# A change to a kernel

A Trainium2 kernel in Tile for eight cores. Each change is traced through the code before it is run; then its result is given, and at the end why.

## The inputs

From the reference program:

~~~python
D_MODEL = 1024
BATCH = 1
SEQ = 1024
DEPTH = 1
GRID_W = 64
CTX_LEN = 256
MIX_WIDTH = D_MODEL
POOL_WIDTH = MIX_WIDTH // 2
N_POOL_GROUPS = 4
POOL_GROUP_DIM = POOL_WIDTH // N_POOL_GROUPS
POOL_WINDOWS = (2, 4, 8, 16)
ATTN_WIDTH = MIX_WIDTH - POOL_WIDTH
N_HEADS = 8
HEAD_DIM = ATTN_WIDTH // N_HEADS
NA_KH = 8
NA_KW = 16
NA_QB = 16
NA_KB = 32
NA_NCB = GRID_W // NA_QB
D_FF = 4 * D_MODEL
N_MOD = 6
EPS = 1e-6
kernel_name = 'hybrid_pool_natten_dit_block'
_drawn_inputs = setup_float32
def setup_float32(seed: int = 0) -> dict:
    key = jax.random.key(0)
    ks = jax.random.split(key, 17)
    D = D_MODEL
    nrm = jax.random.normal
    return {
        'x': nrm(ks[0], (BATCH, SEQ, D), jnp.float32),
        'c': nrm(ks[1], (BATCH, D), jnp.float32),
        'ctx': nrm(ks[2], (BATCH, CTX_LEN, D), jnp.float32),
        'c_ctx': nrm(ks[3], (D,), jnp.float32),
        'w_mod': nrm(ks[4], (DEPTH, D, N_MOD * D), jnp.float32) * (0.5 * D ** -0.5),
        'b_mod': nrm(ks[5], (DEPTH, N_MOD * D), jnp.float32) * 0.02,
        'g_pre_mix': 1.0 + 0.1 * nrm(ks[6], (DEPTH, D), jnp.float32),
        'g_post_mix': 1.0 + 0.1 * nrm(ks[7], (DEPTH, D), jnp.float32),
        'g_pre_mlp': 1.0 + 0.1 * nrm(ks[8], (DEPTH, D), jnp.float32),
        'g_post_mlp': 1.0 + 0.1 * nrm(ks[9], (DEPTH, D), jnp.float32),
        'w_in': nrm(ks[10], (DEPTH, D, POOL_WIDTH + 3 * ATTN_WIDTH), jnp.float32) * D ** -0.5,
        'pool_w': nrm(ks[11], (DEPTH, N_POOL_GROUPS, POOL_GROUP_DIM, POOL_GROUP_DIM), jnp.float32) * POOL_GROUP_DIM ** -0.5,
        'pool_scale': 1.0 + 0.1 * nrm(ks[12], (DEPTH, POOL_WIDTH), jnp.float32),
        'rpb': 0.1 * nrm(ks[13], (DEPTH, N_HEADS, 2 * NA_KH - 1, 2 * NA_KW - 1), jnp.float32),
        'w_out': nrm(ks[14], (DEPTH, MIX_WIDTH, D), jnp.float32) * MIX_WIDTH ** -0.5,
        'w_mlp_in': nrm(ks[15], (DEPTH, D, D_FF), jnp.float32) * D ** -0.5,
        'w_mlp_out': nrm(ks[16], (DEPTH, D_FF, D), jnp.float32) * D_FF ** -0.5,
    }
def setup_float32(seed=0):
    import zlib
    import numpy as np
    out = dict(_drawn_inputs(seed))
    spreads = {}
    factors = {'rpb': 8.0}
    for name, (base, spread) in spreads.items():
        noise = np.random.default_rng([zlib.crc32(name.encode()), seed]).standard_normal(out[name].shape)
        drawn = base * np.exp(spread * noise) if base else spread * noise
        out[name] = __import__('jax').numpy.asarray(drawn.astype(out[name].dtype))
    for name, factor in factors.items():
        out[name] = (out[name] * factor).astype(out[name].dtype)
    return out
def setup_inputs():
    return {k: jnp.asarray(v).astype(jnp.bfloat16) for k, v in setup_float32(0).items()}
~~~

## The kernel

This version passes the check below.

~~~python
from concourse import mybir, bass
from concourse.replica_groups import get_cc_xor_peer_info
import numpy as np
import ml_dtypes
from contextlib import ExitStack
BF = mybir.dt.bfloat16
F32 = mybir.dt.float32
AF = mybir.ActivationFunctionType
OP = mybir.AluOpType
AX = mybir.AxisListType
BFNP = ml_dtypes.bfloat16
G8 = [list(range(8))]
NEG = -1.0e30
DBG = False
def input_shard_spec():
    return {
        "w_mlp_in": (None, None, "hbm"),
        "w_mlp_out": (None, "hbm", None),
        "rpb": (None, ("core_a", "core_b", "hbm"), None, None),
        "ctx": (None, ("core_a", "core_b", "hbm"), None),
    }
def _mask_tables():
    tok = np.arange(1024)
    row, col = tok // 64, tok % 64
    qh = np.zeros((64, 1024), np.float32)
    km = np.zeros((64, 1024), np.float32)
    for r in range(16):
        qh[r] = row == r
        rs = min(max(r - 4, 0), 8)
        km[r] = np.where((row >= rs) & (row < rs + 8), 0.0, NEG)
    grp = [0, 1, 2, 0]
    for n in range(4):
        kc0 = min(max(16 * n - 8, 0), 32)
        for qc in range(16):
            i = 16 + grp[n] * 16 + qc
            qg = 16 * n + qc
            qs = min(max(qg - 8, 0), 48)
            qh[i] += (col == qg)
            inblk = (col >= kc0) & (col < kc0 + 32)
            ok = (col >= qs) & (col < qs + 16)
            km[i] = np.where(inblk, np.where(ok, 0.0, NEG), km[i])
    qh = qh.reshape(64, 2, 8, 4, 16).transpose(0, 1, 3, 4, 2).reshape(64, 1024)
    return np.stack([qh, km]).astype(BFNP)
def _pool_tables():
    out = np.zeros((4, 128, 400), np.float32)
    for g, w in enumerate((2, 4, 8, 16)):
        lo = w // 2
        hi = w - 1 - lo
        B = np.zeros((1024, 1024), np.float32)
        for t in range(1024):
            s, e = max(t - lo, 0), min(t + hi + 1, 1024)
            B[s:e, t] = 1.0 / (e - s)
            B[t, t] -= 1.0
        out[g, :, 0:128] = B[0:128, 0:128]
        out[g, :, 128:256] = B[128:256, 128:256]
        out[g, :, 256:384] = B[896:1024, 896:1024]
        out[g, :, 384:392] = B[0:128, 128:136]
        out[g, :, 392:400] = B[256:384, 248:256]
    return out.astype(BFNP)
def kernel(tc, ins, outs):
    nc = tc.nc
    out = outs[0]
    V, S, P, T, SY = nc.vector, nc.scalar, nc.gpsimd, nc.tensor, nc.sync
    x, win, wmod = ins["x"], ins["w_in"], ins["w_mod"]
    pid = nc.partition_id()
    mask_d = nc.inline_tensor(_mask_tables(), name="mask_d")
    pool_d = nc.inline_tensor(_pool_tables(), name="pool_d")
    id_d = nc.inline_tensor(np.eye(128).astype(BFNP), name="id_d")
    def dbg(name, ap, dt=BF):
        if DBG:
            shp = [int(s) for s in ap.shape]
            d = nc.dram_tensor("dbg_" + name, shp, dt)
            SY.dma_start(out=d.ap() if hasattr(d, "ap") else d[tuple(slice(None) for _ in shp)], in_=ap)
    with tc.sbuf_pool(name="sb", bufs=1) as sb, tc.sbuf_pool(name="wk", bufs=3) as wk, ExitStack() as late_ps:
        ps1 = ExitStack()
        order = ExitStack()
        order.enter_context(tc.manual_schedule(engines={mybir.EngineType.PE, mybir.EngineType.DVE, mybir.EngineType.Activation}))
        pbig = ps1.enter_context(tc.psum_pool(name="pbig", bufs=2))
        psm = ps1.enter_context(tc.psum_pool(name="psm", bufs=4))
        def big(name):
            return pbig.tile([128, 2, 512], F32, name=name, tag="big")
        def sm(shape, dt, name):
            return psm.tile(shape, dt, name=name, tag="sm")
        def gated(i, g):
            if g is not None:
                tc.add_manual_dep(i.ins, g.ins.name, mybir.DependencyInfo(mybir.DependencyClass.Sync, mybir.DependencyReason.DATA), reason="order of the loads")
        ident = sb.tile([128, 128], BF, name="ident")
        crow = sb.tile([16, 128], BF, name="crow")
        xown = sb.tile([128, 1024], BF, name="xown")
        S.dma_start(out=crow[0:8, :], in_=ins["c"].rearrange("o (a p) -> (o a) p", p=128))
        SY.dma_start(out=xown[:], in_=x[0].rearrange("(q r t) d -> r q t d", q=4, r=8, t=32)[bass.ds(pid, 1)])
        S.dma_start(out=crow[8:16, :], in_=ins["c_ctx"].rearrange("(a p) -> a p", p=128))
        S.dma_start(out=ident[:], in_=id_d[:, :])
        wm1 = sb.tile([128, 8, 256], BF, name="wm1")
        SY.dma_start(out=wm1[:], in_=wmod[0, :, bass.ds(pid * 256, 256)].rearrange("(k p) n -> p k n", p=128))
        cown = sb.tile([32, 1024], BF, name="cown")
        SY.dma_start(out=cown[:], in_=ins["ctx"][0])
        vrow = sb.tile([84, 128], BF, name="vrow")
        SY.dma_start(out=vrow[0:48, :], in_=ins["b_mod"].rearrange("o (a p) -> (o a) p", p=128))
        SY.dma_start(out=vrow[48:56, :], in_=ins["g_pre_mix"].rearrange("o (a p) -> (o a) p", p=128))
        Esb = sb.tile([23, 64], BF, name="Esb")
        V.memset(Esb[:], 0.0)
        SY.dma_start(out=Esb[4:19, 16:47], in_=ins["rpb"][0, 0])
        wi = sb.tile([128, 8, 256], BF, name="wi")
        for i, base in enumerate((512, 0, 1024, 1536)):
            SY.dma_start(out=wi[:, :, 64 * i:64 * i + 64],
                         in_=win[0, :, bass.ds(pid * 64 + base, 64)].rearrange("(k p) n -> p k n", p=128))
        Ed = nc.dram_tensor("Ed", [23, 64], BF)
        Td = nc.dram_tensor("Td", [48, 736], BF)
        SY.dma_start(out=Ed[:, :], in_=Esb[:])
        for i, nm in enumerate(("g_post_mix", "g_pre_mlp", "g_post_mlp")):
            SY.dma_start(out=vrow[56 + 8 * i:64 + 8 * i, :], in_=ins[nm].rearrange("o (a p) -> (o a) p", p=128))
        SY.dma_start(out=vrow[80:84, :], in_=ins["pool_scale"].rearrange("o (a p) -> (o a) p", p=128))
        nhalf = sb.tile([128, 1], F32, name="nhalf")
        P.memset(nhalf[:], -0.5)
        epsb = sb.tile([128, 1], F32, name="epsb")
        P.memset(epsb[:], 1e-6)
        warm = sb.tile([128, 1], F32, name="warm")
        S.activation(warm[:], epsb[:], AF.Exp)
        kTc = sb.tile([128, 256], BF, name="kTc")
        P.memset(kTc[64:128, :], 0.0)
        def rstd_of(ss, n, name):
            b_ = sb.tile([n, 2], F32, name=name + "_b")
            V.tensor_scalar(b_[:, 0:1], ss[:, 0:1], 1.0 / 1024, 1e-6, OP.mult, OP.add)
            V.scalar_tensor_tensor(b_[:, 1:2], ss[:, 1:2], 1.0 / 1024, b_[:, 0:1], OP.mult, OP.add)
            rs = sb.tile([n, 1], F32, name=name + "_rs")
            P.tensor_tensor(rs[:], b_[:, 1:2], nhalf[0:n, :], OP.pow)
            return rs
        def sumsq(src, n, name):
            ss = sb.tile([n, 2], F32, name=name + "_ss")
            jk = sb.tile([128, 2, 512], BF, name=name + "_jk", tag="jk")
            S.activation(jk[0:n, 0, :], src[:, 0:512], AF.Square, accum_out=ss[:, 0:1])
            V.scalar_tensor_tensor(jk[0:n, 1, :], src[:, 512:1024], 1.0, src[:, 512:1024], OP.mult, OP.mult, accum_out=ss[:, 1:2])
            return ss
        hot = sb.tile([128, 512], BF, name="hot", tag="yr")
        V.memset(hot[:], 1.0)
        phot = big("phot")
        def heat(n):
            for _ in range(n):
                T.matmul(phot[:, 0, :], lhsT=hot[:, 0:128], rhs=hot[:], start=True, stop=True)
        heat(5)
        pt = sm([128, 16], BF, "p_sil")
        T.transpose(pt[:], crow[:], ident[0:16, 0:16])
        heat(5)
        cf = sb.tile([128, 16], F32, name="cf")
        V.tensor_copy(cf[:], pt[:])
        cneg = sb.tile([128, 16], F32, name="cneg")
        V.tensor_scalar(cneg[:], cf[:], -1.0, 80.0, OP.mult, OP.min)
        cex = sb.tile([128, 16], F32, name="cex")
        S.activation(cex[:], cneg[:], AF.Exp)
        xss = sumsq(xown, 128, "nx")
        rx = rstd_of(xss, 128, "nx")
        V.tensor_scalar(cex[:], cex[:], 1.0, None, OP.add)
        V.reciprocal(cex[:], cex[:])
        sT = sb.tile([128, 2, 8], BF, name="sT")
        V.tensor_tensor(sT[:].rearrange("p a b -> p (a b)"), cex[:], cf[:], OP.mult)
        m1 = sb.tile([128, 4], F32, name="m1")
        m1all = sb.tile([128, 8, 4], F32, name="m1all")
        pm1 = sm([128, 2, 2], F32, "p_m1")
        for j in range(2):
            for k in range(8):
                T.matmul(pm1[:, j, :], lhsT=wm1[:, k, 128 * j:128 * j + 128], rhs=sT[:, :, k], start=(k == 0), stop=(k == 7))
        S.activation(m1[:], pm1[:].rearrange("p a b -> p (a b)"), AF.Copy)
        xn = sb.tile([128, 1024], BF, name="xn", tag="xa")
        V.tensor_scalar(xn[:], xown[:], rx[:, 0:1], None, OP.mult)
        xs = sb.tile([128, 4, 8, 32], BF, name="xs")
        for hf in range(2):
            p = sm([128, 8, 64], BF, "p_x")
            for k in range(8):
                T.transpose(p[:, k, :], xn[64 * hf:64 * hf + 64, 128 * k:128 * k + 128], ident[64 * hf:64 * hf + 64, 64 * hf:64 * hf + 64])
            for s_ in range(2):
                if hf == 0:
                    V.tensor_copy(xs[:, s_, :, :], p[:, :, 32 * s_:32 * s_ + 32])
                else:
                    gx = S.activation(xs[:, 2 + s_, :, :], p[:, :, 32 * s_:32 * s_ + 32], AF.Copy)
        vec = sb.tile([128, 84], F32, name="vec")
        pv = sm([128, 56], BF, "p_v")
        T.transpose(pv[:], vrow[0:56, :], ident[0:56, 0:56])
        V.tensor_copy(vec[:, 0:56], pv[:])
        heat(12)
        css = sumsq(cown, 32, "nc")
        rc = rstd_of(css, 32, "nc")
        xT = sb.tile([128, 4, 8, 8, 32], BF, name="xT", tag="xg")
        cT = sb.tile([128, 8, 8, 32], BF, name="cT")
        cs = sb.tile([128, 8, 32], BF, name="cs")
        qT = sb.tile([128, 1024], BF, name="qT")
        kT = sb.tile([128, 1024], BF, name="kT")
        for t, o in enumerate((15, 7, -1)):
            SY.dma_start(
                out=bass.AP(Td[:, :].tensor, t * 16 * 736, [[32, 23], [736, 16], [1, 32]]),
                in_=bass.AP(Ed[:, :].tensor, 16 + o, [[64, 23], [-1, 16], [1, 32]]))
        gated(SY.dma_start(out=qT[64:128, :], in_=mask_d[0, :, :]), gx)
        gated(SY.dma_start(out=kT[64:128, :], in_=mask_d[1, :, :]), gx)
        bias = sb.tile([128, 2, 3, 384], BF, name="bias")
        for a in range(2):
            for t in range(3):
                SY.dma_start(out=bias[:, a, t, :],
                             in_=bass.AP(Td[:, :].tensor, t * 16 * 736 + (11, 7)[a] * 32,
                                         [[736, 16], [-32, 8], [1, 384]]))
        ptab = sb.tile([128, 400], BF, name="ptab")
        with tc.collective(replica_groups=G8, shared_outs=[m1all[:], xT[:, 0], xT[:, 1], xT[:, 2], xT[:, 3], cT[:]], sems=6) as cc:
            cc.remote_dma_broadcast_einops(m1all[:], m1[:], remote_sem=cc.sems[0], repeat="R p f -> S p R f")
            for q in range(4):
                cc.remote_dma_broadcast_einops(xT[:, q].rearrange("p r k t -> p r (k t)"), xs[:, q].rearrange("p k t -> p (k t)"),
                                               remote_sem=cc.sems[1 + q], repeat="R p f -> S p R f")
            cc.wait_inc(cc.sems[0], 16, acquire=[m1all[:]])
            mm = sb.tile([128, 16, 2], F32, name="mm")
            V.tensor_tensor(mm[:], m1all[:].rearrange("p r (j v) -> p (r j) v", v=2),
                            vec[:, 0:16].rearrange("p (a o) -> p a o", o=1).to_broadcast([128, 16, 2]), OP.add)
            av = sb.tile([128, 8, 2], F32, name="av")
            V.scalar_tensor_tensor(av[:], mm[:, 8:16, :], 1.0,
                                   vec[:, 48:56].rearrange("p (a o) -> p a o", o=1).to_broadcast([128, 8, 2]), OP.add, OP.mult)
            wa = sb.tile([128, 8, 256], BF, name="wa")
            wc = sb.tile([128, 8, 128], BF, name="wc")
            for k in range(8):
                if k % 3 == 2:
                    S.activation(wa[:, k, :], wi[:, k, :], AF.Copy, scale=av[:, k, 0:1])
                else:
                    V.tensor_scalar(wa[:, k, :], wi[:, k, :], av[:, k, 0:1], None, OP.mult)
                if k == 0:
                    shb = sb.tile([128, 8, 2], BF, name="shb")
                    V.tensor_copy(shb[:], mm[:, 0:8, :])
            cn = sb.tile([32, 1024], BF, name="cn")
            V.tensor_scalar(cn[:], cown[:], rc[:, 0:1], None, OP.mult)
            def shifts():
                psh = sm([128, 3], F32, "p_sh")
                for c_, lo, n in ((0, 0, 1), (1, 128, 2)):
                    for k in range(8):
                        T.matmul(psh[:, c_:c_ + n], lhsT=wi[:, k, lo:lo + 128], rhs=shb[:, k, 0:n], start=(k == 0), stop=(k == 7))
                V.tensor_copy(shf[:], psh[:])
            shf = sb.tile([128, 3], F32, name="shf")
            for k in range(8):
                if k % 2:
                    S.activation(wc[:, k, :], wi[:, k, 128:256], AF.Copy, scale=av[:, k, 1:2])
                else:
                    P.tensor_scalar(wc[:, k, :], wi[:, k, 128:256], av[:, k, 1:2], None, OP.mult)
            for q in range(4):
                cc.wait_inc(cc.sems[1 + q], 16, acquire=[xT[:, q]])
            uT = sb.tile([128, 1024], BF, name="uT")
            vn = sb.tile([128, 4, 16, 32], BF, name="vn")
            VU = sb.tile([128, 4, 6, 64], BF, name="VU")
            Vc = sb.tile([128, 2, 64], BF, name="Vc")
            vTc = sb.tile([128, 256], BF, name="vTc")
            pps = {}
            def projB(q, evac=True):
                pB = pps[q] = sm([128, 256], F32, "projB")
                for k in range(8):
                    T.matmul(pB[:], lhsT=wa[:, k, 128:256], rhs=xT[:, q, :, k, :], start=(k == 0), stop=(k == 7))
                if evac:
                    projBe(q)
            def projBe(q):
                pB = pps[q]
                S.activation(kT[0:64, 256 * q:256 * q + 256], pB[0:64, :], AF.Identity, bias=shf[0:64, 1:2])
                pv_ = pB[64:128, :]
                S.activation(vn[64:128, 0::3, 4 * q:4 * q + 4, :], pv_.rearrange("p (r n c) -> p n r c", n=2, c=32), AF.Identity, bias=shf[64:128, 1:2])
                for n in (1, 2):
                    S.activation(vn[64:128, n, 4 * q:4 * q + 4, :], pv_.rearrange("p (r c) -> p r c", c=64)[:, :, 16 * n - 8:16 * n + 24],
                                 AF.Identity, bias=shf[64:128, 1:2])
            def projA(q, evac=True):
                pA = pps["A", q] = sm([128, 256], F32, "projA")
                for k in range(8):
                    T.matmul(pA[:], lhsT=wa[:, k, 0:128], rhs=xT[:, q, :, k, :], start=(k == 0), stop=(k == 7))
                if evac:
                    projAe(q)
            def projAe(q):
                pA = pps["A", q]
                V.tensor_scalar(qT[0:64, :].rearrange("p (a c r) -> p a r c", a=2, r=8)[:, q // 2, 4 * (q % 2):4 * (q % 2) + 4, :],
                                pA[0:64, :].rearrange("p (r c) -> p r c", c=64), shf[0:64, 0:1], 0.125, OP.add, OP.mult)
                V.tensor_scalar(uT[64:128, 256 * q:256 * q + 256], pA[64:128, :], shf[64:128, 0:1], None, OP.add)
            def transV(q):
                p = sm([128, 4, 64], BF, "p_v")
                for n in range(4):
                    T.transpose(p[:, n, :], vn[64:128, n, 4 * q:4 * q + 4, :].rearrange("p a b -> p (a b)"), ident[64:128, 64:128])
                V.tensor_copy(VU[:, q, 0:4], p[:])
            def transU(q):
                p = sm([128, 2, 64], BF, "p_u")
                for b in range(2):
                    T.transpose(p[:, b, :], uT[64:128, 256 * q + 128 * b:256 * q + 128 * b + 128], ident[64:128, 64:128])
                V.tensor_copy(VU[:, q, 4:6], p[:])
            projB(0, False)
            shifts()
            projBe(0)
            projA(0)
            p = sm([128, 8, 32], BF, "p_cx")
            for k in range(8):
                T.transpose(p[:, k, :], cn[:, 128 * k:128 * k + 128], ident[0:32, 0:32])
            V.tensor_copy(cs[:], p[:])
            cc.remote_dma_broadcast_einops(cT[:].rearrange("p r k t -> p r (k t)"), cs[:].rearrange("p k t -> p (k t)"),
                                           remote_sem=cc.sems[5], repeat="R p f -> S p R f")
            cc.wait_inc(cc.sems[5], 16, acquire=[cT[:]])
            projB(1)
            projA(1)
            transV(0)
            transU(0)
            projB(2)
            transV(1)
            transU(1)
        gated(SY.dma_start(out=ptab[:], in_=pool_d[bass.ds(pid // 2, 1), :, :].rearrange("a p n -> p (a n)")), gx)
        wm2 = sb.tile([128, 8, 512], BF, name="wm2", tag="wa8")
        for k in range(4):
            gated(SY.dma_start(out=wm2[:, 2 * k:2 * k + 2, :],
                               in_=wmod[0, 256 * k:256 * k + 256, bass.ds(pid * 512 + 2048, 512)].rearrange("(k p) n -> p k n", p=128)), gx)
        pw = sb.tile([64, 8, 128], BF, name="pw")
        gated(SY.dma_start(out=pw[:], in_=ins["pool_w"][0].rearrange("g (h c) d -> c (g h) d", h=2)), gx)
        wo = sb.tile([128, 8, 1024], BF, name="wo")
        def loadwo(k, g):
            gated(SY.dma_start(out=wo[:, 2 * k:2 * k + 2, :], in_=ins["w_out"][0, 256 * k:256 * k + 256, :].rearrange("(k p) n -> p k n", p=128)), g)
        for k in range(3):
            loadwo(k, gx)
        xres = sb.tile([128, 1024], BF, name="xres")
        xv = x[0].rearrange("(a r n q) d -> a n q r d", a=2, r=8, n=4, q=16)
        pc = sm([128, 256], F32, "p_c")
        for k in range(8):
            T.matmul(pc[:], lhsT=wc[:, k, :], rhs=cT[:, :, k, :], start=(k == 0), stop=(k == 7))
        S.activation(kTc[0:64, :], pc[0:64, :], AF.Identity, bias=shf[0:64, 2:3])
        S.activation(vTc[64:128, :], pc[64:128, :], AF.Identity, bias=shf[64:128, 2:3])
        transV(2)
        def ctxV():
            p = sm([128, 2, 64], BF, "p_vc")
            T.transpose(p[:, 0, :], vTc[64:128, 64:192], ident[64:128, 64:128])
            T.transpose(p[0:64, 1, :], vTc[64:128, 0:64], ident[64:128, 64:128])
            T.transpose(p[64:128, 1, :], vTc[64:128, 192:256], ident[64:128, 64:128])
            V.tensor_copy(Vc[:], p[:])
        send = sb.tile([64, 8, 128], BF, name="send")
        dsend = sb.tile([64, 8, 128], BF, name="dsend")
        def pool_d_(a):
            p = sm([64, 512], F32, "p_d")
            ub = lambda b: VU[:, b // 2, 4 + b % 2, :]
            for bl in range(4):
                b = 4 * a + bl
                t0 = 0 if b == 0 else (256 if b == 7 else 128)
                T.matmul(p[:, 128 * bl:128 * bl + 128], lhsT=ub(b), rhs=ptab[:, t0:t0 + 128], start=True, stop=False)
                if b > 0:
                    T.matmul(p[:, 128 * bl:128 * bl + 8], lhsT=ub(b - 1), rhs=ptab[:, 384:392], start=False, stop=(b == 7))
                if b < 7:
                    T.matmul(p[:, 128 * bl + 120:128 * bl + 128], lhsT=ub(b + 1), rhs=ptab[:, 392:400], start=False, stop=True)
            return V.tensor_copy(dsend[:, 4 * a:4 * a + 4, :].rearrange("p n (q r) -> p n q r", r=8),
                                 p[:].rearrange("p (r n q) -> p n q r", r=8, n=4))
        drecv = sb.tile([64, 8, 128], BF, name="drecv")
        recv = sb.tile([64, 8, 128], BF, name="recv")
        m2 = sb.tile([128, 4], F32, name="m2")
        m2all = sb.tile([128, 8, 4], F32, name="m2all")
        mv = sb.tile([128, 32], F32, name="mv")
        gg = sb.tile([128, 3, 8], BF, name="gg")
        GG = sb.tile([128, 3, 1024], BF, name="GG")
        Gd = nc.dram_tensor("Gd", [24, 128], BF)
        def mod2():
            pv2 = sm([128, 84], BF, "p_v2")
            T.transpose(pv2[:], vrow[:], ident[0:84, 0:84])
            V.tensor_copy(vec[:, 56:84], pv2[:, 56:84])
            pm2 = sm([128, 4], F32, "p_m2")
            for j in range(4):
                for k in range(8):
                    T.matmul(pm2[:, j:j + 1], lhsT=wm2[:, k, 128 * j:128 * j + 128], rhs=sT[:, 0, k:k + 1], start=(k == 0), stop=(k == 7))
            V.tensor_copy(m2[:], pm2[:])
        def exchange():
            with tc.collective(replica_groups=G8, shared_outs=[m2all[:], drecv[:]], sems=2) as cc:
                cc.remote_dma_broadcast_einops(m2all[:], m2[:], remote_sem=cc.sems[0], repeat="R p f -> S p R f")
                cc.remote_dma_broadcast_einops(drecv[:], dsend[:], remote_sem=cc.sems[1], rearrange="R p S f -> S p R f")
                cc.wait_inc(cc.sems[0], 16, acquire=[m2all[:]])
                cc.wait_inc(cc.sems[1], 16, acquire=[drecv[:]])
        PG = []
        def loadG(i, g=None):
            gated(SY.dma_start(out=GG[:, i, :], in_=bass.AP(Gd[:, :].tensor, 1024 * i, [[0, 128], [1, 1024]])), g)
        def gains():
            V.tensor_tensor(mv[:], m2all[:].rearrange("p r j -> p (r j)"), vec[:, 16:48], OP.add)
            V.tensor_tensor(gg[:, 0, :], mv[:, 0:8], vec[:, 56:64], OP.mult)
            V.scalar_tensor_tensor(gg[:, 1, :], mv[:, 16:24], 1.0, vec[:, 64:72], OP.add, OP.mult)
            V.tensor_tensor(gg[:, 2, :], mv[:, 24:32], vec[:, 72:80], OP.mult)
        def gainsT():
            PG.append(sm([24, 128], BF, "p_gg"))
            T.transpose(PG[0][:], gg[:].rearrange("p a b -> p (a b)"), ident[:])
        def gainsD():
            grow = sb.tile([24, 128], BF, name="grow")
            V.tensor_copy(grow[:], PG[0][:])
            SY.dma_start(out=Gd[:, :], in_=grow[:])
            for i in range(2):
                loadG(i)
        gat = xT[:].rearrange("p q r k t -> p (q r k t)").rearrange("p (j h f) -> p j h f", j=8, h=2)
        W1 = sb.tile([128, 8, 8, 256], BF, name="W1")
        W2 = sb.tile([128, 16, 1024], BF, name="W2")
        def loadW1(c_, g):
            gated(SY.dma_start(out=W1[:, c_], in_=ins["w_mlp_in"][0, :, 256 * c_:256 * c_ + 256].rearrange("(k p) n -> p k n", p=128)), g)
        def loadW2(k, g):
            gated(SY.dma_start(out=W2[:, 2 * k:2 * k + 2, :],
                               in_=ins["w_mlp_out"][0, 256 * k:256 * k + 256, :].rearrange("(k p) n -> p k n", p=128)), g)
        qv = qT[:].rearrange("p (a n t) -> p a n t", a=2, n=4)
        kv = kT[:].rearrange("p (r c) -> p r c", c=64)
        KC0 = (0, 8, 24, 32)
        MX = {}
        SC, PR, SU, RI, PTP, PO, OB, PT = {}, {}, {}, {}, {}, {}, {}, {}
        def qk(j):
            a, n = j // 4, j % 4
            t = (0, 1, 1, 2)[n]
            k0 = 4 * a
            lq = qv[:, a, n]
            sc = SC[j] = big("sc")
            kk = lambda r0, r1: kv[:, k0 + r0:k0 + r1, KC0[n]:KC0[n] + 32]
            T.matmul(sc[:, 0, 0:256], lhsT=lq, rhs=kk(0, 8), start=True, stop=False)
            T.matmul(sc[:, 0, 0:256], lhsT=ident[:], rhs=bias[:, a, t, 0:256], start=False, stop=True)
            T.matmul(sc[:, 0, 256:320], lhsT=lq, rhs=kTc[:, 0:64], start=True, stop=True)
            T.matmul(sc[:, 1, 0:128], lhsT=lq, rhs=kk(8, 12), start=True, stop=False)
            T.matmul(sc[:, 1, 0:128], lhsT=ident[:], rhs=bias[:, a, t, 256:384], start=False, stop=True)
            T.matmul(sc[:, 1, 128:320], lhsT=lq, rhs=kTc[:, 64:256], start=True, stop=True)
            if j >= 2:
                for i in range(2 if j >= 4 else 1):
                    T.matmul(sc[:, i, 320:512], lhsT=ident[:], rhs=qT[:, 0:192], start=True, stop=True)
        def maxm(j):
            mx = MX[j] = wk.tile([128, 1], F32, name="mx", tag="mx")
            V.tensor_reduce(mx[:], SC[j][:, :, 0:320], AX.XY, OP.max, negate=True)
        def soft(j):
            mx = MX[j]
            pr = PR[j] = wk.tile([128, 2, 320], BF, name="pr", tag="pr")
            su = SU[j] = wk.tile([128, 1], F32, name="su", tag="su")
            return S.activation(pr[:], SC[j][:, :, 0:320], AF.Exp, bias=mx[:, 0:1], accum_out=su[:, 0:1])
        def ptr(j):
            pr = PR[j]
            ptp = PTP[j] = sm([128, 5, 128], BF, "ptp")
            T.transpose(ptp[:, 0, :], pr[:, 0, 0:128], ident[:])
            T.transpose(ptp[:, 1, :], pr[:, 0, 128:256], ident[:])
            T.transpose(ptp[:, 2, :], pr[:, 1, 0:128], ident[:])
            T.transpose(ptp[:, 3, :], pr[:, 1, 128:256], ident[:])
            T.transpose(ptp[0:64, 4, :], pr[:, 0, 256:320], ident[:])
            T.transpose(ptp[64:128, 4, :], pr[:, 1, 256:320], ident[:])
        def pvm(j):
            a, n = j // 4, j % 4
            pT = PT[j]
            po = PO[j] = sm([128, 64], F32, "p_o")
            vch = [VU[:, a, n, :], VU[:, a + 1, n, :], VU[:, a + 2, n, :], Vc[:, 0, :], Vc[:, 1, :]]
            for i in range(5):
                T.matmul(po[:], lhsT=pT[:, i, :], rhs=vch[i], start=(i == 0), stop=(i == 4))
        def ptc(j):
            pT = PT[j] = wk.tile([128, 5, 128], BF, name="pT", tag="pT")
            V.tensor_copy(pT[:], PTP[j][:])
        def obm(j):
            ob = OB[j] = wk.tile([128, 64], BF, name="ob", tag="ob")
            S.activation(ob[:], PO[j][:], AF.Copy, scale=RI[j][:, 0:1])
        def otr(j):
            pot = sm([64, 128], F32, "p_ot")
            T.matmul(pot[:], lhsT=OB[j][:], rhs=ident[:], start=True, stop=True)
            return S.activation(send[:, j, :], pot[:], AF.Copy)
        def rec(j):
            ri = RI[j] = wk.tile([128, 1], F32, name="ri", tag="ri")
            V.reciprocal(ri[:], SU[j][:])
        mixT = sb.tile([128, 4, 128], BF, name="mixT")
        mixA = sb.tile([128, 4, 128], BF, name="mixA")
        COLS = ((0, 512), (512, 768), (768, 1024))
        pmx = []
        def wo_alloc(i):
            if i < 2:
                t = pbig.tile([128, 512], F32, name="pmx", tag="big")
            else:
                t = sm([128, 512], F32, "pmx")
            pmx.append(t[:, 0:(512, 256, 256)[i]])
        def wo_pool(i, k0, k1):
            for k in range(k0, k1):
                T.matmul(pmx[i], lhsT=mixT[:, k, :], rhs=wo[:, k, COLS[i][0]:COLS[i][1]], start=(k == 0), stop=False)
        def poolmix():
            for g in range(4):
                for h in range(2):
                    T.matmul(py[:, g, :], lhsT=pw[:, 2 * g + h, :], rhs=drecv[:, 2 * g + h, :], start=(h == 0), stop=(h == 1))
            V.tensor_tensor(mixT[:], py[:], vec[:, 80:84].rearrange("p (a o) -> p a o", o=1).to_broadcast([128, 4, 128]), OP.mult)
        for j in range(8):
            qk(j)
            maxm(j)
            if j >= 3:
                otr(j - 3)
            if j >= 2:
                pvm(j - 2)
                obm(j - 2)
            if j == 1:
                ctxV()
                projA(2, False)
            if j == 2:
                projB(3, False)
            if j == 3:
                projA(3, False)
            if j == 5:
                pool_d_(1)
                exchange()
            if j == 6:
                gainsT()
            if j >= 1:
                ptr(j - 1)
                rec(j - 1)
                ptc(j - 1)
            if j == 1:
                projAe(2)
            if j == 3:
                projAe(3)
                mod2()
                transU(2)
            if j == 4:
                transV(3)
                transU(3)
                pool_d_(0)
            if j == 5:
                gains()
            if j == 6:
                gainsD()
            gs = soft(j)
            if j == 2:
                projBe(3)
            if j == 5:
                loadwo(3, gs)
                gated(SY.dma_start(out=xres[:], in_=xv[bass.ds(pid // 4, 1), bass.ds(pid % 4, 1)]), gs)
            if j == 6:
                loadW1(0, gs)
        py = sm([128, 4, 128], F32, "p_y")
        poolmix()
        otr(5)
        pvm(6)
        obm(6)
        ptr(7)
        rec(7)
        ptc(7)
        otr(6)
        wo_alloc(0)
        wo_pool(0, 0, 2)
        pvm(7)
        obm(7)
        wo_pool(0, 2, 4)
        gl = otr(7)
        wo_alloc(1)
        wo_pool(1, 0, 4)
        wo_alloc(2)
        wo_pool(2, 0, 4)
        phot = sm([128, 512], F32, "phot2")
        for _ in range(3):
            T.matmul(phot[:], lhsT=ident[:], rhs=wo[:, 0, 0:512], start=True, stop=True)
        with tc.collective(replica_groups=G8, shared_outs=[recv[:]], sems=1) as cc:
            cc.remote_dma_broadcast_einops(recv[:], send[:], remote_sem=cc.sems[0], rearrange="R p S f -> S p R f")
            cc.wait_inc(cc.sems[0], 16, acquire=[recv[:]])
        rv2 = recv[:].rearrange("p (g h) t -> p h g t", h=2)
        V.tensor_copy(mixA[0:64, :, :], rv2[:, 0])
        gate = V.tensor_copy(mixA[64:128, :, :], rv2[:, 1])
        for c_ in range(1, 5):
            loadW1(c_, gate)
        for i, (lo, hi) in enumerate(COLS):
            for k in range(4):
                T.matmul(pmx[i], lhsT=mixA[:, k, :], rhs=wo[:, 4 + k, lo:hi], start=False, stop=(k == 3))
        warm2 = sb.tile([128, 1], F32, name="warm2")
        tc.add_manual_dep(S.activation(warm2[:], nhalf[:], AF.Sqrt, scale=-1.0).ins, gl.ins.name,
                          mybir.DependencyInfo(mybir.DependencyClass.NoSync, mybir.DependencyReason.DATA), reason="table after the last exp")
        def sd_of(ssb, b_, name):
            sd = sb.tile([128, 1], F32, name=name + "_sd")
            S.activation(sd[:], ssb, AF.Sqrt, scale=1.0 / 1024, bias=b_[:, 0:1])
            return sd
        def b_of(ssa, name):
            b_ = sb.tile([128, 1], F32, name=name + "_b")
            V.tensor_scalar(b_[:], ssa, 1.0 / 1024, 1e-6, OP.mult, OP.add)
            return b_
        def recip(sd, name):
            rs = sb.tile([128, 1], F32, name=name + "_rs")
            V.reciprocal(rs[:], sd[:])
            return rs
        x1 = sb.tile([128, 1024], BF, name="x1")
        h2 = sb.tile([128, 2, 8, 129], BF, name="h2")
        V.tensor_copy(h2[:, 0, :, 128], mv[:, 8:16])
        jk = sb.tile([128, 1024], BF, name="pm_jk", tag="jk")
        jk3 = sb.tile([128, 512], BF, name="pm_jk3")
        sy = sb.tile([128, 3], F32, name="pm_sy")
        s2 = sb.tile([128, 3], F32, name="pm_s2")
        yg = sb.tile([128, 1024], BF, name="pm_yg", tag="t1")
        xa = sb.tile([128, 1024], BF, name="xa", tag="xa")
        bs = sb.tile([128, 4], F32, name="pm_bs")
        C0, C1, C2 = [slice(lo, hi) for lo, hi in COLS]
        for i, c_ in enumerate((C0, C1, C2)):
            S.activation(jk[:, c_], pmx[i], AF.Square, accum_out=sy[:, i:i + 1])
            V.tensor_tensor(yg[:, c_], pmx[i], GG[:, 0, c_], OP.mult)
            if i == 0:
                V.tensor_scalar(bs[:, 0:1], sy[:, 0:1], 1.0 / 1024, 1e-6, OP.mult, OP.add)
            if i == 1:
                V.scalar_tensor_tensor(bs[:, 1:2], sy[:, 1:2], 1.0 / 1024, bs[:, 0:1], OP.mult, OP.add)
        r1 = recip(sd_of(sy[:, 2:3], bs[:, 1:2], "pm"), "pm")
        yr = sb.tile([128, 512], BF, name="pm_yr", tag="yr")
        V.scalar_tensor_tensor(x1[:, C0], yg[:, C0], r1[:, 0:1], xres[:, C0], OP.mult, OP.add)
        for i, c_ in enumerate((C1, C2)):
            S.activation(yr[:, 256 * i:256 * i + 256], yg[:, c_], AF.Copy, scale=r1[:, 0:1])
            V.tensor_tensor(x1[:, c_], yr[:, 256 * i:256 * i + 256], xres[:, c_], OP.add)
        S.activation(jk[:, C0], x1[:, C0], AF.Square, accum_out=s2[:, 0:1])
        P.tensor_tensor(xa[:, C0], x1[:, C0], GG[:, 1, C0], OP.mult)
        V.scalar_tensor_tensor(jk3[:, 0:256], x1[:, C1], 1.0, x1[:, C1], OP.mult, OP.mult, accum_out=s2[:, 1:2])
        S.activation(jk[:, C2], x1[:, C2], AF.Square, accum_out=s2[:, 2:3])
        V.tensor_tensor(xa[:, C1], x1[:, C1], GG[:, 1, C1], OP.mult)
        V.tensor_scalar(bs[:, 2:3], s2[:, 1:2], 1.0 / 1024, 1e-6, OP.mult, OP.add)
        V.scalar_tensor_tensor(bs[:, 3:4], s2[:, 0:1], 1.0 / 1024, bs[:, 2:3], OP.mult, OP.add)
        sd2 = sd_of(s2[:, 2:3], bs[:, 3:4], "n2")
        V.tensor_tensor(xa[:, C2], x1[:, C2], GG[:, 1, C2], OP.mult)
        r2 = recip(sd2, "n2")
        dg = sb.tile([128, 128], BF, name="dg")
        V.tensor_scalar(dg[:], ident[:], r2[:, 0:1], None, OP.mult)
        ph2 = sm([128, 512], F32, "phot3")
        for _ in range(13):
            T.matmul(ph2[:], lhsT=ident[:], rhs=wo[:, 0, 0:512], start=True, stop=True)
        for hf in range(4):
            p = sm([128, 2, 128], F32, "p_h2")
            for k in range(2):
                c0 = 256 * hf + 128 * k
                T.matmul(p[:, k, :], lhsT=xa[:, c0:c0 + 128], rhs=dg[:], start=True, stop=True)
            if hf % 2 == 0:
                S.activation(h2[:, 0, 2 * hf:2 * hf + 2, 0:128], p[:], AF.Copy)
            else:
                V.tensor_copy(h2[:, 0, 2 * hf:2 * hf + 2, 0:128], p[:])
        order.close()
        ps1.close()
        pz = late_ps.enter_context(tc.psum_pool(name="pz", bufs=8, reuse_waits="tile"))
        def z(shape, dt, name):
            return pz.tile(shape, dt, name=name, tag="z")
        def pair(cc, dst, src, sem):
            for arm in tc.SwitchCoreId([mybir.EngineType.Pool], n=128):
                p = get_cc_xor_peer_info(arm.logical, 1)
                cc.remote_dma(dst, src, remote_sem=sem, pid=p.peer_pid, routing_id=p.peer_routing_id, dma_engine_mask=p.peer_dma_mask)
        ypr = sb.tile([128, 1024], BF, name="ypr")
        ysd = sb.tile([128, 1024], BF, name="ysd")
        fin = sb.tile([128, 2, 512], BF, name="fin")
        with tc.collective(replica_groups=G8, shared_outs=[h2[:, 1], ypr[:], xT[:]], sems=16) as cc:
            pair(cc, h2[:, 1].rearrange("p a b -> p (a b)"), h2[:, 0].rearrange("p a b -> p (a b)"), cc.sems[0])
            cc.wait_inc(cc.sems[0], 16, acquire=[h2[:, 1]])
            act = sb.tile([128, 16, 2, 128], BF, name="act", tag="wa8")
            NOWN = 4
            gtile = sb.tile([128, 1], BF, name="gtile")
            gw = V.tensor_copy(gtile[:], h2[:, 1, 0, 0:1])
            for c_ in range(5, 8):
                loadW1(c_, gw)
            loadG(2, gw)
            for k in range(8):
                loadW2(k, gw)
            def mlp1(m, lo, hi):
                w = lambda k: W1[:, m // 2, k, 128 * (m % 2):128 * (m % 2) + 128]
                ph = z([128, 2, 129], F32, "p_h")
                for k in range(8):
                    T.matmul(ph[:, 0:hi - lo, :], lhsT=w(k), rhs=h2[:, lo:hi, k, :], start=(k == 0), stop=(k == 7))
                rl = wk.tile([128, 2, 128], BF, name="rl", tag="rl")
                sp = wk.tile([128, 1], F32, name="sp", tag="sp")
                V.tensor_copy(sp[:], ph[:, 0, 128:129])
                S.activation(rl[:, 0:hi - lo, :], ph[:, 0:hi - lo, 0:128], AF.Relu, bias=sp[:, 0:1])
                V.tensor_tensor(act[:, m, lo:hi, :], rl[:, 0:hi - lo, :], rl[:, 0:hi - lo, :], OP.mult)
            for m in range(NOWN):
                mlp1(m, 0, 1)
            for m in range(NOWN, 16):
                mlp1(m, 0, 2)
            for m in range(NOWN):
                mlp1(m, 1, 2)
            pq = [z([128, 512], F32, "mlp2") for _ in range(2)]
            for hf in range(2):
                for m in range(16):
                    T.matmul(pq[hf][:], lhsT=act[:, m, 1, :], rhs=W2[:, m, 512 * hf:512 * hf + 512], start=(m == 0), stop=(m == 15))
            V.tensor_copy(ysd[:, 0:512], pq[0][:])
            S.activation(ysd[:, 512:1024], pq[1][:], AF.Copy)
            pair(cc, ypr[:], ysd[:], cc.sems[1])
            cc.wait_inc(cc.sems[1], 16, acquire=[ypr[:]])
            cols = ((0, 512), (512, 768), (768, 1024))
            py_ = [z([128, 512], F32, "mlp2o") for _ in cols]
            Gy = GG[:, 2, :]
            ssy = sb.tile([128, 3], F32, name="py_ss")
            jky = sb.tile([128, 2, 512], BF, name="py_jk", tag="jk")
            yg = sb.tile([128, 1024], BF, name="py_yg", tag="t1")
            bsum = sb.tile([128, 1], F32, name="py_b1")
            for i, (lo, hi) in enumerate(cols):
                pb = py_[i][:, 0:hi - lo]
                for m in range(16):
                    T.matmul(pb, lhsT=act[:, m, 0, :], rhs=W2[:, m, lo:hi], start=(m == 0), stop=(m == 15))
                    if m == 13:
                        T.matmul(pb, lhsT=ident[:], rhs=ypr[:, lo:hi], start=False, stop=False)
                S.activation(jky[:, 0, 0:hi - lo], pb, AF.Square, accum_out=ssy[:, i:i + 1])
                if i < 2:
                    V.tensor_tensor(yg[:, lo:hi], pb, Gy[:, lo:hi], OP.mult)
                if i == 1:
                    b0 = b_of(ssy[:, 0:1], "py")
                    V.scalar_tensor_tensor(bsum[:], ssy[:, 1:2], 1.0 / 1024, b0[:], OP.mult, OP.add)
            rs = recip(sd_of(ssy[:, 2:3], bsum, "py"), "py")
            yr = sb.tile([128, 512], BF, name="py_yr", tag="yr")
            S.activation(yr[:, 0:256], yg[:, 512:768], AF.Copy, scale=rs[:, 0:1])
            S.activation(yr[:, 256:512], py_[2][:, 0:256], AF.Copy, scale=rs[:, 0:1])
            V.scalar_tensor_tensor(fin[:, 0, :], yg[:, 0:512], rs[:, 0:1], x1[:, 0:512], OP.mult, OP.add)
            V.tensor_tensor(fin[:, 1, 0:256], yr[:, 0:256], x1[:, 512:768], OP.add)
            V.tensor_tensor(yg[:, 768:1024], yr[:, 256:512], Gy[:, 768:1024], OP.mult)
            V.tensor_tensor(fin[:, 1, 256:512], yg[:, 768:1024], x1[:, 768:1024], OP.add)
            for arm in tc.SwitchCoreId([mybir.EngineType.Pool], n=128):
                r = arm.logical % 8
                if r == 0:
                    for q in range(1, 8):
                        rr = get_cc_xor_peer_info(arm.logical - r + q, q)
                        for h in range(2):
                            cc.wait_inc(cc.sems[2 * q + h], bin(rr.peer_dma_mask).count("1"), acquire=[gat[:, q, h, :]])
                else:
                    p = get_cc_xor_peer_info(arm.logical, r)
                    for h in range(2):
                        cc.remote_dma(gat[:, r, h, :], fin[:, h, :], remote_sem=cc.sems[2 * r + h], pid=p.peer_pid, routing_id=p.peer_routing_id, dma_engine_mask=p.peer_dma_mask)
        ov = out[0].rearrange("(a r n q) d -> a n q r d", a=2, r=8, n=4, q=16)
        for j in range(8):
            src = fin[:] if j == 0 else gat[:, j]
            SY.dma_start(out=ov[j // 4, j % 4], in_=src.rearrange("p h f -> p (h f)"))
~~~

## The check

Each version is built for the chip and then run in the instruction-level simulator with its race detector on. The run must end, and the outputs must be finite and agree with the reference within bounds. A version can fail by a data race, a semaphore race, a deadlock, NaN or inf, wrong values, a read of memory that it has not written, or a refusal by the build. The simulator fills memory that was never written with NaN and refuses most reads of bytes that still belong to an earlier tile. Tile gives a tile its slot at its first write; tiles of one tag take their slots in the order in which the code first writes them, while other ready work may be reordered; a deadlock over slots is found when the kernel is built.

## Change 1, to the kernel above

~~~diff
--- before.py
+++ after.py
@@ -478,7 +478,7 @@
             if j == 5:
                 pool_d_(1)
                 exchange()
-            if j == 6:
+            if j == 5:
                 gainsT()
             if j >= 1:
                 ptr(j - 1)
@@ -494,9 +494,9 @@
                 transV(3)
                 transU(3)
                 pool_d_(0)
+            if j == 4:
+                gains()
             if j == 5:
-                gains()
-            if j == 6:
                 gainsD()
             gs = soft(j)
             if j == 2:
@@ -504,8 +504,6 @@
             if j == 5:
                 loadwo(3, gs)
                 gated(SY.dma_start(out=xres[:], in_=xv[bass.ds(pid // 4, 1), bass.ds(pid % 4, 1)]), gs)
-            if j == 6:
-                loadW1(0, gs)
         py = sm([128, 4, 128], F32, "p_y")
         poolmix()
         otr(5)
@@ -534,7 +532,7 @@
         rv2 = recv[:].rearrange("p (g h) t -> p h g t", h=2)
         V.tensor_copy(mixA[0:64, :, :], rv2[:, 0])
         gate = V.tensor_copy(mixA[64:128, :, :], rv2[:, 1])
-        for c_ in range(1, 5):
+        for c_ in range(4):
             loadW1(c_, gate)
         for i, (lo, hi) in enumerate(COLS):
             for k in range(4):
@@ -621,7 +619,7 @@
             NOWN = 4
             gtile = sb.tile([128, 1], BF, name="gtile")
             gw = V.tensor_copy(gtile[:], h2[:, 1, 0, 0:1])
-            for c_ in range(5, 8):
+            for c_ in range(4, 8):
                 loadW1(c_, gw)
             loadG(2, gw)
             for k in range(8):
@@ -689,6 +687,8 @@
                     for h in range(2):
                         cc.remote_dma(gat[:, r, h, :], fin[:, h, :], remote_sem=cc.sems[2 * r + h], pid=p.peer_pid, routing_id=p.peer_routing_id, dma_engine_mask=p.peer_dma_mask)
         ov = out[0].rearrange("(a r n q) d -> a n q r d", a=2, r=8, n=4, q=16)
-        for j in range(8):
-            src = fin[:] if j == 0 else gat[:, j]
-            SY.dma_start(out=ov[j // 4, j % 4], in_=src.rearrange("p h f -> p (h f)"))
+        ovh = out[0].rearrange("(a r n q) (h f) -> h a n q r f", a=2, r=8, n=4, q=16, h=2)
+        for h in range(2):
+            for j in range(8):
+                src = fin[:, h, :] if j == 0 else gat[:, j, h, :]
+                (SY, S)[j % 2].dma_start(out=ovh[h, j // 4, j % 4], in_=src)
~~~

### Trace

1. The hunks in order.
 - Hunk 1: `gainsT()` moves from iteration j == 6 to j == 5 of the attention loop, still after `exchange()`. It touches the tile `p_gg` (tag "sm", four slots) and reads `gg`.
 - Hunk 2: `gains()` moves from j == 5 to j == 4, and `gainsD()` from j == 6 to j == 5. They touch `m2all`, `mv`, `gg`, `grow`, `Gd` and `GG[:, 0:2]`.
 - Hunk 3: `loadW1(0, gs)` leaves j == 6.
 - Hunk 4: `loadW1` after the `recv` exchange now covers chunks 0 to 3.
 - Hunk 5: the loads gated by `gw` now cover chunks 4 to 7.
 - Hunk 6: the eight output stores become sixteen, by halves, alternating between the queues `SY` and `S`.

2. Hunks 3 to 5, coverage of `W1`. Does each chunk still get loaded exactly once before `mlp1`? `range(4)` gives 0, 1, 2, 3 and `range(4, 8)` gives 4, 5, 6, 7, so all eight are written once. `mlp1(m, ...)` reads `W1[:, m // 2, ...]`, from chunk 0 at m = 0 to chunk 7 at m = 15. Both load loops stand above the first `mlp1` call in program order, so each read has its writer. The gate `gate` is an instruction before the loads, and `gw` waits only on `h2[:, 1]`, which does not depend on `W1`. No cycle arises, and only timing changes.

3. Hunk 6, shapes. `fin` is `[128, 2, 512]`, and `gat` is `xT` viewed as `p (j h f)` with j = 8, h = 2, f = 512, that is 8192 elements, which equals 4·8·8·32. `fin[:, h, :]` and `gat[:, j, h, :]` are `[128, 512]`. `ovh[h, j // 4, j % 4]` leaves q, r, f = 16, 8, 512, which is 128 rows of 512. The old form matched `[128, 1024]` to 16, 8, 1024 in the same way. At h = 0, j = 0 the columns are 0 to 511 for a = 0, n = 0; at h = 1, j = 7 they are 512 to 1023 for a = 1, n = 3. The sixteen destinations are disjoint and cover the output.

4. Hunk 6, engines and order. May `S` issue a plain DMA? The Trainium skill's DMA page names SP and ACT as the two HWDGE issuers, and the transfers have equal dtypes and no transpose. The sources are `fin`, written by the last vector instructions, and `gat`, received under `acquire=[gat[:, q, h, :]]` for each q and h inside the collective. Each half is acquired before the stores are traced, and the new stores read exactly those slices. The manual order has been closed by `order.close()` well before. This hunk closes.

5. Hunk 1, slots of "sm". First writes around the move, in code order: j = 4 gives pot(1), po(2), ptp(3), p_v, p_u, p_d(0); j = 5 gives pot(2), po(3), p_d(1), p_gg, ptp(4); j = 6 gives pot(3), po(4), ptp(5). With four slots, p_gg follows p_d(0), which `pool_d_(0)` evacuates in j = 4 by `V.tensor_copy(dsend[:, 4 * a:...` . ptp(4) follows pot(2), evacuated by the activation in `otr`. At j = 6, pot(3) follows po(3), read by `obm(3)` in j = 5; po(4) follows p_d(1), copied in j = 5; ptp(5) follows ptp(4), read by `ptc(4)` in j = 5, ahead of the read of p_gg by `V.tensor_copy(grow[:], PG[0][:])` in `gainsD` of j = 5. Every releasing read is earlier in the fixed order of its engine, so no slot cycle appears. `gainsT()` at j = 5 also precedes `gainsD()` in the same trip, so `PG[0]` exists.

6. Hunk 2, the reads of `gains()`. Its first line is `V.tensor_tensor(mv[:], m2all[:].rearrange("p r j -> p (r j)"), vec[:, 16:48], OP.add)`. `vec[:, 16:48]` was written by `V.tensor_copy(vec[:, 0:56], pv[:])` and `vec[:, 56:80]` by `mod2()` in j = 3, after which j = 4 follows. Those operands are in place.

7. Who writes `m2all`? The tile is made by `m2all = sb.tile([128, 8, 4], F32, name="m2all")`, with no memset. The only writer is the broadcast in `exchange()`: `cc.remote_dma_broadcast_einops(m2all[:], m2[:], ...)`, acquired by `cc.wait_inc(cc.sems[0], 16, acquire=[m2all[:]])`. `exchange()` is called under `if j == 5:`.

8. The loop by hand. At j = 3, `mod2()` puts this core's `m2` in place, four columns out of the 32 needed; `m2all` is untouched. At j = 4 the order is `qk(4)`, `maxm(4)`, `otr(1)`, `pvm(2)`, `obm(2)`, `ptr(3)`, `rec(3)`, `ptc(3)`, `transV(3)`, `transU(3)`, `pool_d_(0)`, then `gains()`, then `soft(4)`. No `exchange()` has been traced. At j = 5, `pool_d_(1)` and `exchange()` come, and then `gainsT()`. So the read of all 128 bytes per partition of `m2all` stands one trip ahead of their only write. In the kernel before the change, `exchange()` and `gains()` shared trip 5 with `exchange()` first.

9. Could scheduling rescue it? DVE is among the engines of `tc.manual_schedule(engines={... DVE ...})`, so its order is the code's. Dependencies are also taken from accesses in program order: with no earlier writer, `gains()` gets no wait on the exchange, and the later receive is instead held behind the read as a write after read. Even the `shared_outs` handshake of `exchange()` therefore lies after the read.

10. Could another tile have left valid bytes there? `m2all` has its own tag by name in `sb` with one slot, and its slot comes at its first write. Nothing under that name precedes the read. The bytes are either never written or belong to nothing that this tile owns.

11. Downstream of it: `mv` feeds `gg` by `OP.mult`, then `p_gg`, `grow`, `Gd` and `GG`, and `mv[:, 8:16]` feeds `h2[:, 0, :, 128]`. Had the read gone on, memory filled with NaN would spread to `x1` and the output. That is a consequence of the same fault and comes later than the read itself. A race between the remote write and the read is not the first matter, since the later write follows the read in the traced order.

12. Weighing. Hunks 1 and 3 to 6 close. Hunk 2 moves the consumer of `m2all` above the only exchange that fills it, on every core and every schedule. The first event is the vector add of `gains()` at j = 4 reading a tile with no writer. Whether the builder objects already because the tile has no slot is not shown by the printed lines, and either way the fault is the read of unwritten memory. The forecast is a failure by a read of memory never written.

Verdict before the run: it reads memory that it has not written, or goes out of bounds (chance of passing: 2 in 100).

### Result

The version read memory that it had not written, or went out of bounds.

~~~text
concourse.bass_interp.WorkerFailure: Worker process crashed during simulation: 1 (exit code 1), 2 (exit code 1), 3 (exit code 1), 4 (exit code 1), 5 (exit code 1), 6 (exit code 1), 7 (exit code 1), 8 (exit code 1)
Worker 1 raised RuntimeError: Attempt to read data for sbuf tensor m2all_463 (id: 64) accessed memory that's uninitialized
(The other workers' errors are in this exception's `raised`, and on stderr.)
~~~

## Trying a fix

Steps 7 and 8 found this: the unwritten sbuf tensor `m2all_463` is the `m2all` read by `gains()` at j == 4, before the `exchange()` of j == 5. `gains()` must stand after `exchange()` yet before `gainsT()`, which reads `gg`, so it goes between them.

~~~diff
--- before.py
+++ after.py
@@ -480,4 +480,5 @@
                 exchange()
             if j == 5:
+                gains()
                 gainsT()
             if j >= 1:
@@ -495,6 +496,4 @@
                 transU(3)
                 pool_d_(0)
-            if j == 4:
-                gains()
             if j == 5:
                 gainsD()
~~~

Trip 5 now runs `exchange()`, `gains()`, `gainsT()`, `gainsD()`, so `m2all` and `gg` each have a writer first. DVE waits for the peers before `ptc(4)`, but both sources, `m2` and `dsend`, are written earlier, so no cycle forms. The order of the "sm" tiles is unchanged and `grow` still releases `p_gg` before `ptp(5)`. The remaining risk is a fault in the sixteen stores that the crash hid. Chance of passing: 92 in 100.

The patched version passed the check.

The run confirms that with `gains()` between `exchange()` and `gainsT()` the kernel passes; it was not run on a chip. The patch cures the fault. It gives up the earlier trip for `gains()`, while `gainsT()` and `gainsD()` stay at j == 5. As `m2` is written at j == 3, sending the `m2all` part of the exchange right after `mod2()`, with its `acquire=` ahead of `gains()`, is another place to mend. No run tested the other hunks alone.

## Why change 1 failed

`cc.wait_inc(..., acquire=[...])` holds this core's accesses of the listed buffers that come after it in the code, and dependencies are taken in that order, so a read traced earlier does not wait for that count. Before the change `exchange()` and `gains()` shared trip 5 in that order, and the acquire protected the read.

On a chip (not run) the add would take whatever bytes SBUF held, giving wrong modulation terms in `mv` and so in `GG` and `h2`: harm, from the code's own data flow.

The trace in hindsight. The forecast was right, and steps 7 and 8 decided it. A recount of step 5 agrees with it: four first writes back from ptp(4) (p_gg, p_d(1), po(3), pot(2)) stands pot(2), and four back from p_gg stands p_d(0). The first result settles step 12's doubt: the build accepted the kernel, and the simulator refused the read. The patched version keeps the tile order of step 5 and passed.

To carry over. When a consumer of a remotely filled buffer is moved earlier, in an unrolled loop or elsewhere, find the `wait_inc` whose `acquire=` names the buffer and check that the first read meant to see the received bytes still comes after it in the code.
